# A change to a kernel

A Trainium2 kernel in raw Bass. Each change is traced through the code before it is run; then its result is given, and at the end why.

## The inputs

From the reference program:

~~~python
D_MODEL = 1024
BATCH = 1
SEQ = 1024
DEPTH = 1
GRID_W = 64
MIX_WIDTH = D_MODEL
NA_HEADS = 8
NA_HEAD_DIM = 64
NA_WIDTH = NA_HEADS * NA_HEAD_DIM
NA_WIN_R = 8
NA_WIN_C = 16
NA_QCB = 16
NA_KCB = 32
NA_NCB = GRID_W // NA_QCB
HG_HEADS = 4
HG_DK = 128
HG_DV = 128
HG_FDIM = HG_HEADS * HG_DK
HG_WIDTH = HG_HEADS * HG_DV
HG_CHUNK = 64
D_FF = 4 * D_MODEL
RMS_EPS = 1e-6
SPLIT_SIZES = (NA_WIDTH, NA_WIDTH, NA_WIDTH, HG_FDIM, HG_FDIM, HG_FDIM, HG_WIDTH, HG_WIDTH)
D_IN_PROJ = 3 * NA_WIDTH + 3 * HG_FDIM + 2 * HG_WIDTH
kernel_name = "hybrid_natten_hgrn2_encoder_block"
_drawn_inputs = setup_inputs
def setup_inputs(seed: int = 0) -> dict:
    key = jax.random.key(seed)
    ks = jax.random.split(key, 14)
    f32 = jnp.float32
    nrm = lambda k, shape, s: jax.random.normal(k, shape, f32) * s
    return {
        "x": jax.random.normal(ks[0], (BATCH, SEQ, D_MODEL), f32),
        "w_in": nrm(ks[1], (DEPTH, D_MODEL, D_IN_PROJ), D_MODEL ** -0.5),
        "w_out": nrm(ks[2], (DEPTH, MIX_WIDTH, D_MODEL), MIX_WIDTH ** -0.5),
        "attn_norm_w": 1.0 + nrm(ks[3], (DEPTH, D_MODEL), 0.02),
        "mlp_norm_w": 1.0 + nrm(ks[4], (DEPTH, D_MODEL), 0.02),
        "q_norm_w": 1.0 + nrm(ks[5], (DEPTH, NA_HEAD_DIM), 0.02),
        "k_norm_w": 1.0 + nrm(ks[6], (DEPTH, NA_HEAD_DIM), 0.02),
        "rpb": nrm(ks[7], (DEPTH, NA_HEADS, 2 * NA_WIN_R - 1, 2 * NA_WIN_C - 1), 0.02),
        "hg_norm_w": 1.0 + nrm(ks[8], (DEPTH, HG_DV), 0.02),
        "lb_fwd": 1.0 + nrm(ks[9], (DEPTH + 1, HG_FDIM), 0.1),
        "lb_bwd": 1.0 + nrm(ks[10], (DEPTH + 1, HG_FDIM), 0.1),
        "w_up": nrm(ks[11], (DEPTH, D_MODEL, D_FF), D_MODEL ** -0.5),
        "w_down": nrm(ks[12], (DEPTH, D_FF, D_MODEL), D_FF ** -0.5),
    }
def setup_inputs(seed=0):
    import zlib
    import numpy as np
    out = dict(_drawn_inputs(seed))
    spreads = {}
    factors = {'attn_norm_w': 3.204,
     'mlp_norm_w': 10.432,
     'q_norm_w': 8.0,
     'k_norm_w': 8.0,
     'rpb': 64.0,
     'hg_norm_w': 6.439}
    for name, (base, spread) in spreads.items():
        noise = np.random.default_rng([zlib.crc32(name.encode()), seed]).standard_normal(out[name].shape)
        drawn = base * np.exp(spread * noise) if base else spread * noise
        out[name] = __import__('jax').numpy.asarray(drawn.astype(out[name].dtype))
    for name, factor in factors.items():
        out[name] = (out[name] * factor).astype(out[name].dtype)
    return out
~~~

## The kernel

This version passes the check below. Parts that the changes do not touch are left out, as marked.

~~~python
from contextlib import ExitStack
import numpy as np
import concourse.bass as bass
from concourse import mybir
F32 = mybir.dt.float32
F32R = mybir.dt.float32r
U8 = mybir.dt.uint8
I32 = mybir.dt.int32
ALU = mybir.AluOpType
ACT = mybir.ActivationFunctionType
P = 128
D = 1024
S = 1024
KT = D // P
TT = S // P
HALF = 512
NA_HEADS, NA_DIM = 8, 64
PAIRS = NA_HEADS // 2
GRID = 64
NG, NB = 4, 4
BAND = 32
BAND_START = [0, 8, 24, 32]
# ... lines 23 to 44 left out
GATE_MIN = -41.0
RING, STAGE = 4, 2
# ... lines 47 to 56 left out
SET_BANK = (4, 5, 6, 7, 4, 5, 6, 7, 1, 5, 3, 7, 1, 5, 0, 1, 5, 0, 1, 5, 0, 1, 5, 0, 5, 0, 0, 1)
# ... lines 58 to 60 left out
UP_BANK = {1: 0, 2: 0, 6: 1, 7: 2, 4: 2, 5: 3, 3: 3}
# ... lines 62 to 66 left out
C_Q, C_K, C_V, C_HQ, C_FF, C_FB, C_HV, C_HG = [512 * i for i in range(8)]
M_HG, M_NA = 0, NHALF * P
M_END = M_NA + 3 * BIAS_ROWS * BAND
def shape_tables():
# ... lines 71 to 82 left out
    for k, n in enumerate([0, 1, 3]):
        first = np.clip(16 * n + c - 8, 0, GRID - 16) - BAND_START[n]
# ... lines 85 to 92 left out
def weight_tiles():
    order = [("in", C_V + P * c) for c in range(4)]
    for p in range(PAIRS):
        order += [("in", C_Q + P * p), ("in", C_K + P * p)]
    order += [("in", C_HV + P * c) for c in range(4)]
    for h in range(HG_HEADS):
        order += [("in", c + P * h) for c in (C_FF, C_FB, C_HQ)]
# ... lines 100 to 113 stand in the diff
    for h in range(HG_HEADS):
        u += [(k, h, i) for k in ("ff", "fb", "hq") for i in range(2)]
    u += [("hg", h, i) for h in range(HG_HEADS) for i in range(2)]
    return u
UNITS = proj_units()
# ... lines 119 to 125 stand in the diff
FIRST_HEAD = list(range(UNIT[("ff", 0, 0)], UNIT[("hq", 0, 1)] + 1))
PIECES = 10
_steps = [(u, k) for u in range(UNIT[("hq", 0, 1)] + 1, len(UNITS)) for k in range(KT)]
_totals = [6 * KT, 6 * KT, 7 * KT, 7 * KT]
_counts = [[n * (i + 1) // PIECES - n * i // PIECES for i in range(PIECES)] for n in _totals]
UNIT_STEPS = [[[_steps.pop(0) for _ in range(n)] for n in c] for c in _counts]
assert not _steps
HEAD_UNITS = [[[u for u, k in p if k == KT - 1] for p in head] for head in UNIT_STEPS]
BY_ACT = ("hv", "hq")
HEAD_PARTS = 2 * NHALF
def bank_uses(n, by_act):
    return sum((UNITS[i][0] in BY_ACT) == by_act for i in range(n + 1))
def hybrid_block(nc, x, w_in, w_out, attn_norm_w, mlp_norm_w, q_norm_w, k_norm_w, rpb, hg_norm_w,
                 lb_fwd, lb_bwd, w_up, w_down, tables, masks, out):
    ctx = ExitStack()
    with ctx:
        def sem(name):
            return ctx.enter_context(nc.semaphore(name))
# ... lines 144 to 148 left out
        uT_hi = place("uT_hi", [P, KT, S], F32R)
        uT_lo = place("uT_lo", [P, KT, S], F32R)
        w_hi = place("w_hi", [P, RING, 1024], F32R)
        w_lo = place("w_lo", [P, RING, 1024], F32R)
        stage = place("stage", [P, STAGE, 1024], F32)
        tab = place("tab", [P, 3 * P], F32)
        hg_mask = place("hg_mask", [P, NHALF, P], U8, 1)
        norm_w = place("norm_w", [P, 2, KT], F32)
# ... lines 157 to 168 left out
        one_col = place("one_col", [P, 1], F32)
        work = at[0]
        ident, head_mean, all_mean = tab[:, 0:P], tab[:, P:2 * P], tab[:, 2 * P:3 * P]
        q_tiles = place("q_tiles", [P, 2, 2, NG, NB, P], F32R)
# ... lines 173 to 178 left out
        pT_lo = place("pT_lo", [P, 2, 384], F32R)
        bias = place("bias", [P, BIAS_ROWS, BAND], F32)
        rpb_win = place("rpb_win", [P, 12 * RPB_PITCH], F32)
        na_mask = place("na_mask", [P, 3, BIAS_ROWS, BAND], U8, 1)
# ... lines 183 to 190 stand in the diff
        k_both = place("k_both", [P, S], F32)
        forget = place("forget", [P, 2 * S + 8], F32)
        at[0] = work + TT * 512 * 4 + 4 * S * 4
        near_keys = place("near_keys", [P, 3, S], F32)
        far_keys = place("far_keys", [P, 2, S], F32)
        h_gate = place("h_gate", [P, S], F32)
        tmp = place("tmp", [P, 2, HALF], F32)
        gate_t = place("gate_t", [P, HALF], F32)
# ... lines 199 to 204 left out
        BWD, FWD = 0, 1
# ... lines 206 to 258 left out
        first = int(nc.sbuf_base) + 31 & ~31
# ... lines 260 to 297 left out
        def acc_part(p, t):
            i, half = {0: (0, 0), 1: (1, 1), 2: (0, 1), 3: (0, 1), 4: (1, 1), 5: (0, 0), 6: (1, 0)}[p]
            return acc[i][:, t, HALF * half:HALF * half + HALF]
        A11, S1, S2, S4, S3, A12, A22, A21 = range(8)
        def act_part(j, i):
            return u_tok[:, TT - 1, HALF:D] if (j, i) == (1, A22) else abuf[:, i, :]
        na_back = nc.alloc_sbuf_tensor_at("na_back", [P, PAIRS, S], F32, offset=work + TT * 512 * 4)
        assert max(end_attention + 8192, end_hgrn, end_mlp) <= int(nc.sbuf_usable_end), (
            end_attention, end_hgrn, end_mlp, int(nc.sbuf_usable_end))
        bank = [ctx.enter_context(nc.psum_tensor(f"bank{i}", [P, HALF], F32)) for i in range(8)]
        v_dram = [nc.dram_tensor(f"v_dram{i}", [S, 512], F32).ap() for i in range(2)]
        na_dram = nc.dram_tensor("na_dram", [PAIRS * P, S], F32).ap()
        h_dram = nc.dram_tensor("h_dram", [S, D], F32).ap()
        a_dram = nc.dram_tensor("a_dram", [UPS * 7 * P, HALF], F32).ap()
        tab_load = sem("tab_load")
        norm_load = sem("norm_load")
# ... lines 314 to 319 stand in the diff
        dve_own = sem("dve_own")
        sq_done = sem("sq_done")
        u_ready = sem("u_ready")
        uT_done = sem("uT_done")
        uT_act = sem("uT_act")
        uT_dve = sem("uT_dve")
        proj_done = sem("proj_done")
        act_freed = sem("act_freed")
        dve_freed = sem("dve_freed")
        unit_act = sem("unit_act")
# ... lines 330 to 333 left out
        v_stored = [sem(f"v_stored{i}") for i in range(2)]
# ... lines 335 to 415 left out
        cleared = sem("cleared")
# ... lines 417 to 429 left out
        FIRST_QK = UNIT[("q", 0, 0)]
        heads = (slice(0, 64), slice(64, 128))
        def freed(n):
            by_act = UNITS[n][0] in BY_ACT
            return (act_freed if by_act else dve_freed), bank_uses(n, by_act)
# ... lines 435 to 438 left out
        def qk_count(n):
            return sum({"q": 4, "k": 1}[UNITS[i][0]] for i in range(FIRST_QK, n + 1))
# ... lines 441 to 449 left out
            eng.wait_ge(na_store, 16 * PAIRS)
            eng.wait_ge(pv_done, NG * STEPS)
        def out_bank(i, bank0):
# ... lines 453 to 458 stand in the diff
            return q_tiles[heads[h], p % 2, part, g, :, 64 * h:64 * h + 64].rearrange("p n (r c) -> p r n c", c=16)
        def q_source(g2, h):
            return qk_t[heads[h], 2, 256 * g2:256 * g2 + 256].rearrange("p (r n c) -> p r n c", n=NB, c=16)
# ... lines 462 to 467 left out
        def _(sp):
            x_v = x.rearrange("b (t p) d -> p (b t) d", p=P)
            def load_x(t):
                sp.dma_start(x_tok[:, t, :], x_v[:, t, :]).then_inc(x_load[t], 16)
            def load_parameters():
                with nc.allow_non_contiguous_dma(reason="small parameter vectors"):
# ... lines 474 to 477 left out
                    for i, src in enumerate((lb_fwd, lb_bwd)):
                        for r in range(2):
                            sp.dma_start(lb_raw[:, i, r, :], src[r].rearrange("(h d) -> d h", d=P)).then_inc(c_load, 16)
            w_in_v = w_in.rearrange("o (k p) n -> p (o k) n", p=P)
# ... lines 482 to 485 left out
            def load_bias_window(p):
                if p >= 1:
                    sp.wait_ge(bias_done, 9 * p)
                for h in range(2):
                    for r in range(4):
                        src = rpb[2 * p + h, :, 3 - r:15 - r, :].rearrange("c r v -> c (r v)")
                        sp.dma_start(rpb_win[64 * h + 16 * r:64 * h + 16 * r + 16, :], src).then_inc(rpb_load, 16)
            def load_band(s):
# ... lines 494 to 496 left out
                for i, dst in enumerate((v_hi, v_lo)):
                    for r in range(4):
                        src = v_dram[i].rearrange("(g r c) e -> r c g e", r=4, c=GRID)[
# ... lines 500 to 520 stand in the diff
                    if (s + 1) % NB == 0 and (s + 1) // NB < PAIRS:
                        load_bias_window((s + 1) // NB)
                    load_band(s)
                if n == N_IN + RING:
# ... lines 525 to 527 left out
                    sp.wait_ge(decayed, key_step(HG_HEADS - 1, 0))
                    sp.wait_ge(na_store, 16 * PAIRS)
                    sp.dma_start(na_back[:, :, :], na_dram.rearrange("(f p) s -> p f s", p=P)).then_inc(na_load, 16)
                if n == N_IN + RING + 1:
# ... lines 532 to 539 stand in the diff
                                 w_in_v[:, :, where:where + P]).then_inc(w_load[n % STAGE], 16)
                else:
                    sp.dma_start(dst, w_out_v[where]).then_inc(w_load[n % STAGE], 16)
            def load_up(j):
                for f in range(2):
                    if j == 0:
                        sp.wait_ge(w_split, 2 * (N_TILES - 1 + f))
# ... lines 547 to 551 left out
                    sp.dma_start(up_raw(j, f).rearrange("p (k c) -> p k c", k=KT),
# ... lines 553 to 622 left out
                for t in range(4):
                    sp.wait_ge(summed, 28 * (DOWNS - 1) + 4 * (5 + i) + t + 1)
                    sp.dma_start(out_v[4 * i + t], acc[i][:, t, :]).then_inc(out_store, 16)
            sp.wait_ge(h_store, 16 * TT)
# ... lines 627 to 634 stand in the diff
            def split(i, loaded, used, turn):
                pool.wait_ge(w_load[i % STAGE], loaded)
                if used is not None:
                    pool.wait_ge(w_used, used)
                pool.tensor_tensor(w_hi[:, i, :], stage[:, i % STAGE, :],
                                   one_col[:, 0:1].to_broadcast([P, 1024]), ALU.mult).then_inc(w_split, 1)
                pool.wait_ge(w_split, turn + 1)
# ... lines 642 to 657 stand in the diff
                else:
                    pool.wait_ge(proj_done, len(UNITS))
                    hi, lo = w_late[:, n % 2, 0, :], w_late[:, n % 2, 1, :]
                pool.tensor_tensor(hi, stage[:, n % STAGE, :], one_col[:, 0:1].to_broadcast([P, 1024]),
                                   ALU.mult).then_inc(w_split, 1)
                pool.wait_ge(w_split, 2 * n + 1)
                pool.tensor_tensor(lo, stage[:, n % STAGE, :], hi.bitcast(F32), ALU.subtract).then_inc(w_split, 1)
            def up_lo(n):
                pool.wait_ge(x_hi, n + 1)
                pool.tensor_tensor(ring_part(w_lo, n), up_operand(*UP_SEQ[n]), ring_part(w_hi, n).bitcast(F32), ALU.subtract).then_inc(x_lo, 1)
            def token_sums(t):
                pool.wait_ge(u_ready, TT + 4 + t + 1)
                pool.wait_ge(y_turned, 4)
                low, high = u_tok[:, t, 0:HALF], u_tok[:, 4 + t, 0:HALF]
                pool.tensor_tensor(low, high, low, ALU.subtract).then_inc(t13_sum, 1)
                pool.wait_ge(t13_sum, 2 * t + 1)
                pool.tensor_tensor(high, u_tok[:, 4 + t, HALF:D], high, ALU.subtract).then_inc(t13_sum, 1)
# ... lines 675 to 683 left out
            for m in range(SLOTS):
                pool.wait_ge(b_hi, m + 1)
                pool.tensor_tensor(split_of(m, 1), a_raw[:, m % 4, :, :], split_of(m, 0).bitcast(F32),
                                   ALU.subtract).then_inc(b_lo, 1)
        @block.scalar
        def _(act):
            own = [0]
            def step(ins):
                ins.then_inc(act_own, 1)
                own[0] += 1
# ... lines 694 to 700 stand in the diff
                step(act.activation(rstd[:, norm, t:t + 1], ssq[:, norm, t:t + 1], ACT.Ln,
# ... lines 702 to 712 stand in the diff
                cols = slice(part * HALF, part * HALF + HALF)
                if kind in ("v", "hv", "hq"):
                    act.wait_ge(proj_done, n + 1)
# ... lines 716 to 725 stand in the diff
                        act.wait_ge(score_done, NG * NB * (PAIRS - 1))
                    act.activation(h_v[:, part, 256 * what:256 * what + 256], b[:, 0:256], ACT.Copy).then_inc(act_freed, 1)
                elif kind == "hq":
                    if what:
                        act.wait_ge(q_ready, 2 * what)
                        act.wait_ge(*level_done(what - 1, 0, 1))
                    act.activation(h_q[:, cols], b[:, :], ACT.Copy).then_inc(act_freed, 1)
                elif kind in ("ff", "fb"):
                    d = {"ff": FWD, "fb": BWD}[kind]
                    act.wait_ge(*freed(n))
                    step(act.activation(gate_t[:, :], gate_t[:, :], ACT.Exp, scale=-1.0))
                    step(act.activation(gate_t[:, :], gate_t[:, :], ACT.Ln, bias=one_col[:, 0:1]))
                    step(act.activation(gate_t[:, :], gate_t[:, :], ACT.Exp, scale=-1.0))
                    if what >= 2:
                        act.wait_ge(kT_done, 4 * (what - 1))
                    if what:
                        act.wait_ge(*level_done(what - 1, 1, 1))
                        act.wait_ge(*queries_moved(what - 1, 0, 1))
                        act.wait_ge(far_moved, key_step(what - 1, 0))
                        act.wait_ge(decayed, key_step(what - 1, 0))
                    for odd in range(2):
                        dst = (far(what) if odd == (d == FWD) else near(0))[:, cols]
                        act.activation(dst[:, odd::2], gate_t[:, odd::2], ACT.Identity,
                                       scale=lb_neg[:, 1 - d, what:what + 1],
                                       bias=lb_rest[:, 1 - d, what:what + 1]).then_inc(unit_act, 1)
                    act.activation(forget_of(d)[:, cols], gate_t[:, :], ACT.Identity,
                                   scale=lb_rest[:, 1 - d, what:what + 1],
                                   bias=lb[:, 1 - d, what:what + 1]).then_inc(unit_act, 1)
# ... lines 754 to 769 left out
            def qk_hi(n):
                kind, p, part = UNITS[n]
# ... lines 772 to 874 left out
            def keep_p1(j):
# ... lines 876 to 878 left out
                act.activation(s1[:, j % 2, :], bank[4 * (j % 2)][:, :], ACT.Copy).then_inc(p1_kept, 1)
# ... lines 880 to 894 left out
            def down_weights(m):
# ... lines 896 to 902 left out
                act.activation(down_slot(w_hi, m), down_operand(m), ACT.Copy).then_inc(v_hi_done, 1)
            def down_acts(m):
                act.wait_ge(b_raw[m % 4], 16 * (m // 4 + 1))
                if m < 4:
                    act.wait_ge(up_used, UP_AT[(UPS - 1, 1 if m < 2 else 6)] + 1)
                else:
# ... lines 909 to 929 stand in the diff
                qk_square(n)
                qk_root(n)
                qk_hi(n)
            qk_square(BEFORE - 2)
            for s in range(-2, STEPS):
                qk = BEFORE + s if -2 <= s <= 9 else None
# ... lines 936 to 940 left out
                values = [UNIT[("hv", 0, 0)] + i for i in VALUE_UNITS.get(s, ())]
# ... lines 942 to 1059 left out
        def _(dve):
            own = [0]
            def step(ins):
                ins.then_inc(dve_own, 1)
                own[0] += 1
                dve.wait_ge(dve_own, own[0])
            def normalise_tokens(norm, t):
                dve.wait_ge(sq_done, TT * norm + t + 1)
                if norm == 0:
                    dve.tensor_scalar(x_tok[:, t, :], x_tok[:, t, :], rstd[:, 0, t:t + 1], None, ALU.mult).then_inc(u_ready, 1)
                else:
                    dve.wait_ge(row_load, 16)
                    dve.scalar_tensor_tensor(u_tok[:, t, :], resid[:, t, :], rstd[:, 1, t:t + 1], w_row[:, :],
                                             ALU.mult, ALU.mult).then_inc(u_ready, 1)
            def take_set(g):
                dve.wait_ge(y_hi, g + 1)
                if SETS[g // 4] == 3:
                    dve.wait_ge(h_store, 16 * TT)
# ... lines 1078 to 1093 stand in the diff
                if kind in ("ff", "fb", "hg"):
                    dve.wait_ge(proj_done, n + 1)
                    dve.wait_ge(unit_act, act_hands(n))
                    if UNITS[n - 1][0] == "hg":
                        dve.wait_ge(*freed(n - 1))
                    ins = dve.tensor_scalar(gate_t[:, :], bank[n % 2][:, :], GATE_MIN, None, ALU.max)
                    if kind == "hg":
                        ins.then_inc(unit_dve, 1)
                    else:
                        ins.then_inc(dve_freed, 1)
            def gated_part(h, part):
                n = 2 * h + part
                cols = slice(part * HALF, part * HALF + HALF)
                dve.wait_ge(o_norm, n + 1)
                dve.wait_ge(*freed(UNIT[("hg", h, part)]))
                y = mixer_tile(PAIRS + h)[:, 4 * part:4 * part + 4, :]
                dve.tensor_tensor(y, y, h_gate[:, cols].rearrange("p (c i) -> p c i", i=P), ALU.mult).then_inc(y_done, 1)
            def finish_gate(n):
                kind, what, part = UNITS[n]
                cols = slice(part * HALF, part * HALF + HALF)
                if kind == "hg":
                    dve.wait_ge(unit_act, act_hands(n) + 1)
                    if what:
                        dve.wait_ge(y_done, 2 * what - 1 + part)
                    dve.tensor_tensor(h_gate[:, cols], bank[n % 2][:, :], gate_t[:, :], ALU.mult).then_inc(dve_freed, 1)
                    if what < HG_HEADS - 1:
                        gated_part(what, part)
            def qk_product(n):
                c = "qk".index(UNITS[n][0])
                dve.wait_ge(unit_act, act_hands(n) + 1)
# ... lines 1124 to 1127 left out
            def qk_lo(n):
                kind, p, part = UNITS[n]
                dve.wait_ge(*freed(n))
                dve.wait_ge(unit_act, act_hands(n + 1))
                if kind == "k":
                    cols = slice(part * HALF, part * HALF + HALF)
# ... lines 1134 to 1226 left out
            def chain_states(h):
# ... lines 1228 to 1230 left out
                for d in range(2):
                    for j in range(2):
                        chunks = (((0, 1, 2, 3), (4, 5, 6)), ((7, 6, 5, 4), (3, 2, 1)))[d][j]
                        dve.wait_ge(upd_done, 4 * h + 2 * d + j + 1)
                        for k, c in enumerate(chunks):
                            src = bank[4 + 2 * d + j][:, P * k:P * k + P]
                            dst = state[:, d, c - d, :]
                            if c == (0, 7)[d]:
                                ins = dve.tensor_copy(dst, src)
                            else:
                                last = state[:, d, c - 1 if d == 0 else c, :]
                                ins = dve.scalar_tensor_tensor(dst, last, chunk_decay(1 - d, c), src, ALU.mult, ALU.add)
                            if k < len(chunks) - 1:
                                step(ins)
                        ins.then_inc(st_done, 1)
                        dve.wait_ge(st_done, 4 * h + 2 * d + j + 1)
            def head_result(h):
                for part in range(2):
# ... lines 1249 to 1251 left out
                    dve.scalar_tensor_tensor(y, bank[6 + part][:, :].rearrange("p (c i) -> p c i", i=P), gnorm[:, 0:1],
                                             tmp[:, part, :].rearrange("p (c i) -> p c i", i=P),
                                             ALU.mult, ALU.mult).then_inc(o_norm, 1)
            def mixer_lo(b):
                for f in range(FBLK):
                    k = FBLK * b + f
                    dve.wait_ge(m_hi, k + 1)
                    hi, lo, src = mixed[b][:, 0, f, :], mixed[b][:, 1, f, :], mixer_tile(k)
                    if b >= 2:
                        hi, lo = (a.rearrange("p (c i) -> p c i", i=P) for a in (hi, lo))
# ... lines 1262 to 1282 stand in the diff
            dve.wait_ge(lb_exp, 1)
            step(dve.tensor_scalar(lb[:, :, :], lb[:, :, :], BIG, 1.0, ALU.min, ALU.add))
            step(dve.reciprocal(lb[:, :, :], lb[:, :, :]))
            step(dve.tensor_scalar(lb_rest[:, :, :], lb[:, :, :], -1.0, 1.0, ALU.mult, ALU.add))
            step(dve.tensor_scalar(lb_neg[:, :, :], lb[:, :, :], 1.0, None, ALU.subtract))
            dve.tensor_scalar(qk_w[:, 0:1], qk_w[:, 0:1], -float(NA_DIM) ** -0.5, None, ALU.mult).then_inc(params, 1)
            dve.wait_ge(params, 1)
            for n in range(FIRST_QK, BEFORE - 2):
                qk_product(n)
                qk_lo(n)
            for s in range(-2, STEPS + 1):
                qk = BEFORE + s if -2 <= s <= 9 else None
# ... lines 1295 to 1496 left out
        def _(pe):
            def product(dst, a, b, first=True, last=True, skip=False):
                pe.matmul(dst, a[0], b[0], start=first, stop=False, skip_group_check=skip)
                pe.matmul(dst, a[0], b[1], start=False, stop=False, skip_group_check=skip)
# ... lines 1501 to 1515 stand in the diff
                if p in (1, 2):
                    pe.wait_ge(u_ready, TT + 4)
                elif p == 3:
                    pe.wait_ge(u_ready, TT + 8)
# ... lines 1520 to 1533 left out
                    pe.wait_ge(added, 48)
                for t in range(4):
                    at_ = col + P * k
                    ins = pe.transpose(bank[SET_BANK[g]][:, P * t:P * t + P], u_tok[:, t0 + t, at_:at_ + P], ident)
# ... lines 1538 to 1554 stand in the diff
                        w = [t[:, r:r + 2, P * k:P * k + P] for t in ring]
                        dst = b[:, 0:256]
                        first = pe.matmul(dst, a[0], w[0], start=k == 0, stop=False)
                        if k == 0 and done:
                            first.then_inc(w_used, done)
                        pe.matmul(dst, a[0], w[1], start=False, stop=False)
                        ins = pe.matmul(dst, a[1], w[0], start=False, stop=k == KT - 1)
# ... lines 1562 to 1568 stand in the diff
                        u = [t[:, k, part * HALF:part * HALF + HALF] for t in uT]
                        first = pe.matmul(b[:, :], w[0], u[0], start=k == 0, stop=False)
                        if k == 0 and done:
                            first.then_inc(w_used, done)
                        pe.matmul(b[:, :], w[0], u[1], start=False, stop=False)
                        ins = pe.matmul(b[:, :], w[1], u[0], start=False, stop=k == KT - 1)
                if ks[-1] == KT - 1:
                    ins.then_inc(proj_done, 1)
            def take_steps(steps):
                for n in sorted({n for n, _ in steps}):
                    projection(n, [k for m, k in steps if m == n])
            def qk_average(n):
                pe.wait_ge(qk_sq, n - FIRST_QK + 1)
                if n > FIRST_QK:
                    pe.wait_ge(unit_act, act_hands(n - 1) + 1)
                pe.matmul(bank[7][:, :], head_mean, qk_t[:, 0, :], start=True, stop=True).then_inc(qk_mean, 1)
            def score_tiles(s, groups):
# ... lines 1586 to 1589 left out
                for g in groups:
# ... lines 1591 to 1594 left out
                    cols = slice(BAND_START[n], BAND_START[n] + BAND)
# ... lines 1596 to 1598 left out
            def transpose_probs(s, kg):
# ... lines 1600 to 1603 left out
                for j, g in enumerate(KG_GROUPS[kg]):
                    at = TILE_OFF[g] + P * (kg - KG0[g])
                    ins = pe.transpose(bank[4 + i % 2][:, P * j:P * j + P], probs[:, s % 2, at:at + P], ident)
# ... lines 1607 to 1620 left out
            def level(h, i):
                for cg in range(2):
# ... lines 1623 to 1637 left out
                    for c in range(4 * cg, 4 * cg + 4):
# ... lines 1639 to 1642 left out
                        ins = pe.matmul(bank[2 + cg][:, P * (c % 4):P * (c % 4) + P], k, q, start=True, stop=True)
                    ins.then_inc(lev_done, 1)
            def chunk_products(h, share):
# ... lines 1646 to 1648 left out
                for d in range(2):
# ... lines 1650 to 1653 left out
                    else:
                        pe.wait_ge(mix_done, 2 * STEPS)
                        pe.wait_ge(unit_act, act_hands(UNIT[("hv", 0, 0)]))
                    for cg in range(2):
                        for c in range(4 * cg, 4 * cg + 4):
                            ins = pe.transpose(bank[4 + 2 * d + cg][:, P * (c % 4):P * (c % 4) + P],
                                               chunk((near(NHALF), far(h))[d], c), ident)
                        ins.then_inc(kT_done, 1)
                for d in range(2):
                    share(2 * d)
                    pe.wait_ge(kT_act, 4 * h + 2 * d + 2)
                    for j in range(2):
                        for k, c in enumerate((((0, 1, 2, 3), (4, 5, 6)), ((7, 6, 5, 4), (3, 2, 1)))[d][j]):
                            ins = pe.matmul(bank[4 + 2 * d + j][:, P * k:P * k + P], chunk(k_tok, c),
                                            h_v[:, c, P * h:P * h + P], start=True, stop=True)
                        ins.then_inc(upd_done, 1)
                    share(2 * d + 1)
            def head_outputs(h):
# ... lines 1672 to 1674 left out
                for part in range(2):
                    for c in range(4 * part, 4 * part + 4):
                        dst = bank[6 + part][:, P * (c % 4):P * (c % 4) + P]
                        pe.matmul(dst, h_v[:, c, P * h:P * h + P], scores[:, c, :], start=True, stop=False)
                        if c >= 1:
                            ins = pe.matmul(dst, state[:, 0, c - 1, :], chunk(query_of(FWD), c), start=False, stop=c == 7)
                        if c <= 6:
                            ins = pe.matmul(dst, state[:, 1, c, :], chunk(query_of(BWD), c), start=False, stop=True)
                    ins.then_inc(o_done, 1)
            def head_means(h):
                for part in range(2):
# ... lines 1686 to 1697 stand in the diff
                projection(n, range(2, KT))
            for s in range(-2, STEPS):
                def share(i):
                    if s in STEP_UNIT:
                        projection(STEP_UNIT[s], range(2 * i, 2 * i + 2))
                    for j in VALUE_UNITS.get(s, ())[i:i + 1]:
                        projection(UNIT[("hv", 0, 0)] + j)
# ... lines 1705 to 1708 left out
                if -2 <= s <= 9:
                    qk_average(BEFORE + s)
# ... lines 1711 to 1741 left out
            def add_product(i, blocks, finished, free):
                t, half = divmod(i, 2)
# ... lines 1744 to 1849 left out
~~~

## The check

Each version is built for the chip and then run in the instruction-level simulator with its race detector on. The run must end, and the outputs must be finite and agree with the reference within bounds. A version can fail by a data race, a semaphore race, a deadlock, NaN or inf, wrong values, a read of memory that it has not written, or a refusal by the build. The simulator fills memory that was never written with NaN and refuses most reads of bytes that still belong to an earlier tile.

## Change 1, to the kernel above

~~~diff
--- before.py
+++ after.py
@@ -100,14 +100,13 @@
     order += [("in", C_HG + P * h) for h in range(HG_HEADS)]
     order += [("out", k) for k in range(KT)]
     return order
-UT_AFTER = {1: (8, 9, 10, 11), 2: (12, 13, 14, 15)}
-UT_SPREAD = {(0, 3): (8, 9, 10, 11), (1, 1): (12, 13, 14, 15)}
-UT_TAKEN = [(8, 9, 10, 11), (12, 13, 14, 15), (), ()]
+V_LOADS = ((0, 1), (1, 2), (2, 4), (4, 6), (6, 8))
+T_PAIRS = TT // 2
 TILES = weight_tiles()
 N_IN = 32
 N_TILES = len(TILES)
 def proj_units():
-    u = [("v", c, t) for c in range(2) for t in range(TT)]
+    u = [("v", 0, t) for t in range(TT)]
     for p in range(PAIRS):
         u += [("q", p, 0), ("q", p, 1), ("k", p, 0), ("k", p, 1)]
     u += [("hv", c, t) for c in range(2) for t in range(TT)]
@@ -119,7 +118,7 @@
 UNIT = {u: n for n, u in enumerate(UNITS)}
 TILE_OF = {("in", c): n for n, (k, c) in enumerate(TILES) if k == "in"}
 COL = {"q": C_Q, "k": C_K, "ff": C_FF, "fb": C_FB, "hq": C_HQ, "hg": C_HG}
-BEFORE = 16 + 6
+BEFORE = TT + 6
 STEP_UNIT = {s: BEFORE + 1 + s for s in range(-2, 9)}
 VALUE_UNITS = {10: (0, 1, 2), 11: (3, 4, 5), 12: (6, 7, 8), 13: (9, 10, 11), 14: (12, 13), 15: (14, 15)}
 BANDS_BEFORE = {14: (2, 3, 4), 15: (5, 6), 16: (7, 8), 17: (9, 10, 11), 18: (12, 13, 14), 19: (15,)}
@@ -183,8 +182,10 @@
         qk_t = place("qk_t", [P, 3, HALF], F32)
         mix_na = place("mix_na", [P, S], F32)
         end_attention = at[0]
-        vs = nc.alloc_sbuf_tensor_at("vs", [P, 2, 2, 256], F32, offset=end_attention)
+        vs = nc.alloc_sbuf_tensor_at("vs", [P, 2, 2, HALF], F32, offset=end_attention)
         x_tok = nc.alloc_sbuf_tensor_at("x_tok", [P, TT, D], F32, offset=work)
+        raw_v = nc.alloc_sbuf_tensor_at("raw_v", [P, 4, HALF], F32, offset=work + TT * D * 4)
+        sq_scratch = nc.alloc_sbuf_tensor_at("sq_scratch", [P, D], F32, offset=work + TT * D * 4 + 8192)
         at[0] = work
         h_v = place("h_v", [P, TT, 512], F32)
         h_q = place("h_q", [P, S], F32)
@@ -314,6 +315,9 @@
         c_load = sem("c_load")
         x_load = [sem(f"x_load{t}") for t in range(TT)]
         w_load = [sem(f"w_load{i}") for i in range(STAGE)]
+        v_w_load = [sem(f"v_w_load{i}") for i in range(len(V_LOADS))]
+        v_w_hi = sem("v_w_hi")
+        v_w_first = sem("v_w_first")
         w_split = sem("w_split")
         w_used = sem("w_used")
         act_own = sem("act_own")
@@ -453,6 +457,14 @@
             return bank[bank0 + (i + 2) % 4]
         def uT_bank(n):
             return bank[4 + n % 4]
+        def v_weight(t, k):
+            return t[:, k // 2, HALF * (k % 2):HALF * (k % 2) + HALF]
+        def v_raw_weight(k):
+            return v_weight(stage, k) if k < 4 else raw_v[:, k - 4, :]
+        def v_bank(t):
+            return bank[t % 4]
+        def turned(g, k):
+            return bank[4 + k % 4][:, 256 * (k // 4):256 * (k // 4) + 256]
         def mixer_tile(k):
             return na_back[:, k, :] if k < PAIRS else h_v[:, :, P * (k - PAIRS):P * (k - PAIRS) + P]
         def q_place(part, p, g, h):
@@ -500,21 +512,31 @@
                             r, BAND_START[n]:BAND_START[n] + BAND, :, P * p:P * p + P]
                         sp.dma_start(dst[32 * r:32 * r + 32, s % 2, :, :].bitcast(F32), src).then_inc(v_load[s % 2], 16)
             w_up_v = w_up.rearrange("o (k p) n -> p (o k) n", p=P)
-            for t in range(4):
+            def load_v_weights(i):
+                a, b = V_LOADS[i]
+                dst = stage[:, :, :].rearrange("p s (k c) -> p (s k) c", c=HALF)[:, a:b, :] if b <= 4 else raw_v[:, a - 4:b - 4, :]
+                sp.dma_start(dst, w_in_v[:, a:b, C_V:C_V + HALF]).then_inc(v_w_load[i], 16)
+            load_x(0)
+            load_v_weights(0)
+            sp.dma_start(tab[:, :], tables).then_inc(tab_load, 16)
+            load_x(1)
+            load_v_weights(1)
+            load_v_weights(2)
+            load_v_weights(3)
+            load_x(2)
+            load_x(3)
+            load_v_weights(4)
+            for t in range(4, TT):
                 load_x(t)
-            sp.dma_start(tab[:, :], tables).then_inc(tab_load, 16)
             for n, (kind, where) in enumerate(TILES):
-                if n == 2:
-                    with nc.allow_non_contiguous_dma(reason="small parameter vector"):
-                        sp.dma_start(norm_w[:, 0, :], attn_norm_w.rearrange("o (k p) -> p (o k)", p=P)).then_inc(norm_load, 16)
-                    for t in range(4, TT):
-                        load_x(t)
+                if n < 4:
+                    continue
                 if n == 4:
                     load_parameters()
                     load_bias_window(0)
                 if n == 10:
                     for i in range(2):
-                        sp.wait_ge(v_stored[i], 32 * 8)
+                        sp.wait_ge(v_stored[i], 32 * 4)
                     load_band(0)
                     load_band(1)
                 for s in BANDS_BEFORE.get(n, ()):
@@ -532,8 +554,7 @@
                     sp.wait_ge(o_done, 2 * HG_HEADS)
                     for t in range(TT):
                         sp.dma_start(resid[:, t, :], x_v[:, t, :]).then_inc(resid_load[t], 16)
-                if n >= STAGE:
-                    sp.wait_ge(w_split, 2 * (n - STAGE + 1))
+                sp.wait_ge(w_split, 2 * (n - 3) if n < 6 else 2 * (n - STAGE + 1))
                 dst = stage[:, n % STAGE, :]
                 if kind == "in":
                     sp.dma_start(dst.rearrange("p (k c) -> p k c", k=KT),
@@ -627,8 +648,8 @@
             for i in range(7):
                 sp.wait_ge(a_store[i], 16 * UPS)
             sp.wait_ge(out_store, 16 * TT)
-            sp.wait_ge(v_stored[0], 32 * 8)
-            sp.wait_ge(v_stored[1], 32 * 8)
+            sp.wait_ge(v_stored[0], 32 * 4)
+            sp.wait_ge(v_stored[1], 32 * 4)
             sp.wait_ge(na_store, 16 * PAIRS)
         @block.gpsimd
         def _(pool):
@@ -642,16 +663,23 @@
                 pool.tensor_tensor(w_lo[:, i, :], stage[:, i % STAGE, :], w_hi[:, i, :].bitcast(F32),
                                    ALU.subtract).then_inc(w_split, 1)
             pool.wait_ge(ready_cols, 2)
-            for i in range(RING):
-                split(i, 16 * (i // STAGE + 1), None, 2 * i)
+            for k in range(KT):
+                hi = v_weight(w_hi, k)
+                if k == 0:
+                    pool.wait_ge(v_w_load[0], 16)
+                    pool.tensor_tensor(hi, v_raw_weight(k), one_col[:, 0:1].to_broadcast([P, HALF]), ALU.mult).then_inc(v_w_first, 1)
+                    pool.wait_ge(v_w_first, 1)
+                else:
+                    pool.wait_ge(v_w_hi, k)
+                pool.tensor_tensor(v_weight(w_lo, k), v_raw_weight(k), hi.bitcast(F32), ALU.subtract).then_inc(w_split, 1)
             def split_turns(first, end):
                 with pool.Fori(first, end, 1) as r:
                     for i in range(RING):
-                        split(i, r * (16 * RING // STAGE) + 16 * (i // STAGE + 1),
+                        split(i, r * (16 * RING // STAGE) + 16 * (i // STAGE + 1) - 32,
                               r * RING + (i + 1 - RING), r * (2 * RING) + 2 * i)
             split_turns(1, N_TILES // RING - 1)
             for n in range(N_TILES - 4, N_TILES):
-                pool.wait_ge(w_load[n % STAGE], 16 * (n // STAGE + 1))
+                pool.wait_ge(w_load[n % STAGE], 16 * (n // STAGE - 1))
                 if n < N_TILES - 2:
                     pool.wait_ge(w_used, n + 1 - RING)
                     hi, lo = w_hi[:, n % RING, :], w_lo[:, n % RING, :]
@@ -694,7 +722,7 @@
                 act.wait_ge(act_own, own[0])
             def rms(norm, t):
                 if norm == 0:
-                    src, scratch = x_tok, vs[:, :, :, :].rearrange("p a b c -> p (a b c)")
+                    src, scratch = x_tok, sq_scratch[:, :]
                 else:
                     src, scratch = resid, u_tok[:, t, :]
                 step(act.activation(scratch, src[:, t, :], ACT.Square, accum_out=ssq[:, norm, t:t + 1]))
@@ -702,11 +730,15 @@
                                     scale=1.0 / D, bias=eps_col[:, 0:1]))
                 act.activation(rstd[:, norm, t:t + 1], rstd[:, norm, t:t + 1], ACT.Exp,
                                scale=-0.5).then_inc(sq_done, 1)
-            def take_uT(norm, n):
-                k, half = n % KT, n // KT
-                act.wait_ge(uT_done, norm * 16 + n + 1)
-                act.activation(uT_hi[:, k, half * HALF:half * HALF + HALF], uT_bank(n)[:, :], ACT.Copy,
-                               scale=norm_w[:, norm, k:k + 1]).then_inc(uT_act, 1)
+            def take_uT(g, k):
+                act.wait_ge(uT_done, 4 * g + k % 4 + 1)
+                if k >= 4:
+                    act.wait_ge(uT_dve, KT * g + k - 3)
+                act.activation(uT_hi[:, k, 256 * g:256 * g + 256], turned(g, k), ACT.Copy,
+                               scale=norm_w[:, 0, k:k + 1]).then_inc(uT_act, 1)
+            def v_weights(k):
+                act.wait_ge(v_w_load[next(i for i, (a, b) in enumerate(V_LOADS) if a <= k < b)], 16)
+                act.activation(v_weight(w_hi, k), v_raw_weight(k), ACT.Copy).then_inc(v_w_hi, 1)
             def unit(n):
                 kind, what, part = UNITS[n]
                 b = bank[n % 2]
@@ -716,10 +748,10 @@
                 if kind == "v":
                     if n >= 2:
                         act.wait_ge(v_stored[n % 2], 32 * (n // 2))
-                    act.activation(vs[:, n % 2, 0, :].bitcast(F32R), b[:, 0:256], ACT.Copy).then_inc(unit_act, 1)
+                    act.activation(vs[:, n % 2, 0, :].bitcast(F32R), v_bank(n)[:, :], ACT.Copy).then_inc(unit_act, 1)
                     act.wait_ge(*freed(n))
                     for i in range(2):
-                        act.dma_start(v_dram[i][P * part:P * part + P, 256 * what:256 * what + 256],
+                        act.dma_start(v_dram[i][P * part:P * part + P, :],
                                       vs[:, n % 2, i, :]).then_inc(v_stored[n % 2], 16)
                 elif kind == "hv":
                     if (what, part) == (0, 0):
@@ -909,21 +941,33 @@
                     act.wait_ge(down_used, m - 3)
                 act.activation(split_of(m, 0), a_raw[:, m % 4, :, :], ACT.Copy).then_inc(b_hi, 1)
             act.preload_act_table_set("natural_log_exp_and_others")
+            with nc.allow_non_contiguous_dma(reason="small parameter vector"):
+                act.dma_start(norm_w[:, 0, :], attn_norm_w.rearrange("o (k p) -> p (o k)", p=P)).then_inc(norm_load, 16)
             act.wait_ge(ready_cols, 2)
-            for t in range(TT):
-                if t == 4:
-                    act.wait_ge(norm_load, 16)
-                    for n in range(KT):
-                        take_uT(0, n)
+            for t in range(2):
                 act.wait_ge(x_load[t], 16)
                 rms(0, t)
+            v_weights(1)
+            act.wait_ge(norm_load, 16)
+            for k in range(KT):
+                take_uT(0, k)
+                if k % 2:
+                    v_weights(2 + k // 2)
+            v_weights(6)
+            v_weights(7)
+            for g in range(1, T_PAIRS):
+                for t in (2 * g, 2 * g + 1):
+                    act.wait_ge(x_load[t], 16)
+                    rms(0, t)
+                for k in range(KT):
+                    take_uT(g, k)
+                unit(2 * g - 2)
+                unit(2 * g - 1)
             for dst, a, b in ((na_mask[:, :, :, :].rearrange("p s r c -> p (s r c)"), M_NA, M_END),
                               (hg_mask[:, :, :].rearrange("p l i -> p (l i)"), M_HG, M_NA)):
                 act.dma_start(dst.bitcast(I32), masks[:, a // 4:b // 4]).then_inc(mask_load, 16)
-            for n in range(FIRST_QK):
-                unit(n)
-                for i in UT_AFTER.get(n, ()):
-                    take_uT(0, i)
+            unit(TT - 2)
+            unit(TT - 1)
             act.wait_ge(lb_diff, 1)
             act.activation(lb[:, :, :], lb[:, :, :], ACT.Exp).then_inc(lb_exp, 1)
             for n in range(FIRST_QK, BEFORE - 2):
@@ -1078,16 +1122,14 @@
                 p, k = SETS[g // 4], g % 4
                 dve.tensor_tensor(set_part(p, 1, k), bank[SET_BANK[g]][:, :], set_part(p, 0, k).bitcast(F32),
                                   ALU.subtract).then_inc(y_lo, 1)
-            def take_uT(norm, n):
-                k, half = n % KT, n // KT
-                dve.wait_ge(uT_act, 16 * norm + n + 1)
-                cols = slice(half * HALF, half * HALF + HALF)
-                dve.scalar_tensor_tensor(uT_lo[:, k, cols], uT_bank(n)[:, :], norm_w[:, norm, k:k + 1],
+            def take_uT(g, k):
+                dve.wait_ge(uT_act, KT * g + k + 1)
+                cols = slice(256 * g, 256 * g + 256)
+                dve.scalar_tensor_tensor(uT_lo[:, k, cols], turned(g, k), norm_w[:, 0, k:k + 1],
                                          uT_hi[:, k, cols].bitcast(F32), ALU.mult, ALU.subtract).then_inc(uT_dve, 1)
             def value_lo(n):
-                b = bank[n % 2]
                 dve.wait_ge(unit_act, act_hands(n) + 1)
-                dve.tensor_tensor(vs[:, n % 2, 1, :].bitcast(F32R), b[:, 0:256], vs[:, n % 2, 0, :],
+                dve.tensor_tensor(vs[:, n % 2, 1, :].bitcast(F32R), v_bank(n)[:, :], vs[:, n % 2, 0, :],
                                   ALU.subtract).then_inc(dve_freed, 1)
             def clamp_gate(n):
                 kind = UNITS[n][0]
@@ -1262,21 +1304,21 @@
                     dve.tensor_tensor(lo, src, hi.bitcast(F32), ALU.subtract).then_inc(m_lo, 1)
             dve.memset(eps_col[:, :], EPS).then_inc(ready_cols, 1)
             dve.memset(one_col[:, :], 1.0).then_inc(ready_cols, 1)
-            for t in range(TT):
-                if t == 4:
+            for g in range(T_PAIRS):
+                for t in (2 * g, 2 * g + 1):
+                    normalise_tokens(0, t)
+                if g == 0:
                     dve.wait_ge(norm_load, 16)
-                    for n in range(KT):
-                        take_uT(0, n)
-                normalise_tokens(0, t)
-            for n in range(FIRST_QK):
-                value_lo(n)
-                for i in UT_AFTER.get(n, ()):
-                    take_uT(0, i)
-                if n == 6:
-                    dve.wait_ge(uT_done, 16)
-                    dve.memset(q_tiles[:, 0, :, :, :, :].bitcast(F32), 0.0).then_inc(cleared, 1)
-                if n == 8:
-                    dve.memset(q_tiles[:, 1, :, :, :, :].bitcast(F32), 0.0).then_inc(cleared, 1)
+                for k in range(KT):
+                    take_uT(g, k)
+                if g:
+                    value_lo(2 * g - 2)
+                    value_lo(2 * g - 1)
+            dve.wait_ge(uT_done, 16)
+            dve.memset(q_tiles[:, 0, :, :, :, :].bitcast(F32), 0.0).then_inc(cleared, 1)
+            value_lo(TT - 2)
+            value_lo(TT - 1)
+            dve.memset(q_tiles[:, 1, :, :, :, :].bitcast(F32), 0.0).then_inc(cleared, 1)
             dve.wait_ge(mask_load, 32)
             dve.wait_ge(c_load, CONSTS)
             dve.tensor_tensor(lb[:, :, :], lb_raw[:, :, 1, :], lb_raw[:, :, 0, :], ALU.subtract).then_inc(lb_diff, 1)
@@ -1501,15 +1543,34 @@
                 return pe.matmul(dst, a[1], b[0], start=False, stop=last, skip_group_check=skip)
             ring = (w_hi, w_lo)
             uT = (uT_hi, uT_lo)
-            def transpose_tokens(n):
-                k, half = n % KT, n // KT
-                b = uT_bank(n)
-                if n >= 4:
-                    pe.wait_ge(uT_dve, n - 3)
-                pe.wait_ge(u_ready, 4 * half + 4)
-                for t in range(4):
-                    ins = pe.transpose(b[:, P * t:P * t + P], x_tok[:, 4 * half + t, P * k:P * k + P], ident)
-                ins.then_inc(uT_done, 1)
+            def transpose_tokens(g):
+                for t in range(2):
+                    pe.wait_ge(u_ready, 2 * g + t + 1)
+                    for k in (0, 4, 1, 5, 2, 6, 3, 7):
+                        if g and t == 0 and k < 4:
+                            pe.wait_ge(uT_dve, KT * (g - 1) + k + 5)
+                        ins = pe.transpose(turned(g, k)[:, P * t:P * t + P], x_tok[:, 2 * g + t, P * k:P * k + P], ident)
+                        if t and k >= 4:
+                            ins.then_inc(uT_done, 1)
+            def value_pair(g):
+                for t in (2 * g, 2 * g + 1):
+                    if t >= 4:
+                        pe.wait_ge(*freed(t - 4))
+                for k in range(KT):
+                    pe.wait_ge(w_split, k + 1)
+                    pe.wait_ge(uT_dve, KT * g + k + 1)
+                    for t in (2 * g, 2 * g + 1):
+                        a = [x_[:, k, P * t:P * t + P] for x_ in uT]
+                        w = [v_weight(x_, k) for x_ in ring]
+                        first = pe.matmul(v_bank(t)[:, :], a[0], w[0], start=k == 0, stop=False)
+                        if (g, t % 2) == (T_PAIRS - 1, 0) and k in (2, 4, 6):
+                            first.then_inc(w_used, 1)
+                        pe.matmul(v_bank(t)[:, :], a[0], w[1], start=False, stop=False)
+                        ins = pe.matmul(v_bank(t)[:, :], a[1], w[0], start=False, stop=k == KT - 1)
+                        if k == KT - 1:
+                            ins.then_inc(proj_done, 1)
+                    if k == (6 if g == 0 else 5) and g + 1 < T_PAIRS:
+                        transpose_tokens(g + 1)
             def turn_set(g):
                 p, k = SETS[g // 4], g % 4
                 t0, col = {1: (0, 0), 2: (0, HALF), 7: (4, 0), 5: (0, 0), 3: (4, HALF), 6: (0, 0), 4: (0, HALF)}[p]
@@ -1538,17 +1599,19 @@
                 ins.then_inc(y_turned, 1)
             def projection(n, ks=range(KT)):
                 kind, what, part = UNITS[n]
-                if n >= 2 and ks[0] == 0:
-                    pe.wait_ge(*freed(n - 2))
+                if ks[0] == 0:
+                    pe.wait_ge(*freed(n - 4 if n < TT + 2 else n - 2))
                 b = bank[n % 2]
                 done = 0
-                if n:
-                    k1, _, p1 = UNITS[n - 1]
-                    done = 2 * (p1 == TT - 1) if k1 in ("v", "hv") else int(p1 == 1)
-                if kind in ("v", "hv"):
-                    tile = TILE_OF[("in", (C_V if kind == "v" else C_HV) + 256 * what)]
+                k1, _, p1 = UNITS[n - 1]
+                if k1 == "hv":
+                    done = 2 * (p1 == TT - 1)
+                else:
+                    done = int(k1 == "v" or p1 == 1)
+                if kind == "hv":
+                    tile = TILE_OF[("in", C_HV + 256 * what)]
                     pe.wait_ge(w_split, 2 * (tile + 2))
-                    pe.wait_ge(uT_dve, 8 if part < 4 else 16)
+                    pe.wait_ge(uT_dve, 32)
                     r = tile % RING
                     for k in ks:
                         a = [t[:, k, P * part:P * part + P] for t in uT]
@@ -1562,7 +1625,7 @@
                 else:
                     tile = TILE_OF[("in", COL[kind] + P * what)]
                     pe.wait_ge(w_split, 2 * (tile + 1))
-                    pe.wait_ge(uT_dve, 16)
+                    pe.wait_ge(uT_dve, 32)
                     r = tile % RING
                     for k in ks:
                         w = [t[:, r, P * k:P * k + P] for t in ring]
@@ -1686,12 +1749,10 @@
                     pe.wait_ge(o_sq, 2 * h + part + 1)
                     pe.matmul(bank[4 + part][:, :], all_mean, tmp[:, part, :], start=True, stop=True).then_inc(o_mean, 1)
             pe.wait_ge(tab_load, 16)
-            for n in range(KT):
-                transpose_tokens(n)
-            for n in range(FIRST_QK + 1):
-                projection(n)
-                for i in UT_AFTER.get(n, ()):
-                    transpose_tokens(i)
+            transpose_tokens(0)
+            for g in range(T_PAIRS):
+                value_pair(g)
+            projection(FIRST_QK)
             for n in range(FIRST_QK + 1, BEFORE - 1):
                 projection(n, range(2))
                 qk_average(n - 1)
~~~

### Trace

1. Hunks in order.
- Constants: `UT_*` tables go, `V_LOADS` and `T_PAIRS` = 4 come; "v" units drop from 16 to 8; `BEFORE` = 14.
- Buffers: `vs` grows to [P,2,2,512]; `raw_v` sits at work+32768 (8192 bytes), `sq_scratch` at work+40960 (4096 bytes).
- Semaphores: `v_w_load` (5), `v_w_hi`, `v_w_first`.
- Helpers: `v_weight`, `v_raw_weight`, `v_bank` (banks 0-3), `turned` (halves of banks 4-7).
- SP: new opening load order, tiles 0-3 skipped, `v_stored` counts 32*4, new `w_split` wait.
- Pool: eight v pieces split, `w_load` counts less 32.
- ACT: scratch, `take_uT`, `v_weights`, full-width units, `norm_w` load, new opening loop.
- DVE: `take_uT`, `value_lo`, opening loop, clears.
- PE: `transpose_tokens(g)`, `value_pair`, and `projection`'s waits and `done`.

2. Unit numbering. `FIRST_QK` falls from 16 to 8, both even, so `bank[n % 2]` keeps its parity. `BEFORE` = 8+6 keeps the same offset from `FIRST_QK`. `_steps` starts at `UNIT[("hq", 0, 1)] + 1`, so its total does not depend on the v count. `act_hands` is left out; the forecast cannot test its body, only that it is called by unit number.

3. Space. `vs` is 2*2*512*4 = 8192 bytes at `end_attention`, and the assertion includes `end_attention + 8192`. `q_tiles` starts at `work` and takes 2*2*4*4*128*4 = 32768 bytes, exactly `x_tok`. `raw_v` and `sq_scratch` therefore cover the 12288 bytes after `q_tiles`.

4. Can an early load hit those bytes? SP now meets `load_bias_window(0)` at n=4 without a preceding split wait. `rpb_win` follows `pT_lo` (3072 bytes), `bias` and the omitted placements. `load_band` indexes `v_hi` and `v_lo` as two slots of 4x128 floats, 4096 bytes each; their placements and the key tiles' are not printed. If they lie in the omitted lines, `rpb_win` is clear of the range with `pT_hi` or one key tile more. No printed line shows an overlap. Before the first `load_band`, at n=10, SP waits `v_stored[i], 32 * 4`, which follows every v projection and hence every raw read.

5. Weight loads. `V_LOADS` pieces 0, 1 and 2-3 land in `stage` viewed as four 512-wide pieces; 4-5 and 6-7 land in `raw_v[:, 0:2]` and `[:, 2:4]`. Each has its own semaphore at 16. `v_raw_weight(k)` addresses the same bytes.

6. Pool against ACT. Pool writes hi 0 and waits `v_w_first` 1. For k≥1 it waits `v_w_hi, k`; ACT issues `v_weights` as 1, then 2, 3, 4, 5 after odd k of `take_uT(0, k)`, then 6, 7. The k-th increment is piece k, so raw and hi are both ready. Each lo increments `w_split`; total 8 = 2*RING, as later turns assume (`r * (2 * RING) + 2 * i` is 8 at r=1).

7. Stage reuse. Tile 4 waits `w_split` 2: pieces 0 and 1, the whole of slot 0. Tile 5 waits 4: slot 1. Tile 6 waits 10, tile 7 waits 12: splits of tiles 4 and 5. ACT's stage reads precede pool's lo through `v_w_hi`. Pool's load counts at r=1 are 16, 16, 32, 32; at r=2, 48 first, which tiles 4, 6 and 8 supply. Late tile 36 waits 16*17 = 272: loads 4, 6, ..., 36 are 17. Consistent.

8. Ring reuse. Tile 4 needs `w_used` 1, tile 7 needs 4. In `value_pair(3)` the first matmul of t=6 at k=2, 4, 6 increments once each; by then both tokens have used pieces 0-1, 2-3, 4-5 and MATMULs complete in program order, as the Trainium skill's TensorE page states. The fourth comes from `projection(8)` with `done = int(k1 == "v" or ...)` = 1. That matmul itself needs tile 4, which needs only 1, so no cycle. Unit 9 gives 0, unit 10 gives 1: the fifth, right for tile 8.

9. Do the transposes collide in PSUM? For each g, PE writes t=0 then t=1 in the order 0,4,1,5,2,6,3,7, incrementing `uT_done` at t=1, k=4..7. When bank 4 is signalled, both its halves are final. ACT waits 4g+k%4+1. For k≥4 ACT also waits `uT_dve` 8g+k-3, which is DVE finishing k-4 in the same bank, so ACT and DVE never read one bank together. DVE reads k after `uT_act` 8g+k+1. The next PE round waits `KT * (g - 1) + k + 5`, DVE finishing k+4. At g=1, k=0 that is 5; at g=3, k=3 it is 24. The PSUM page makes same-bank read pairs a collision; these waits exclude it.

10. Value banks. Tokens 0,1 use banks 0,1; 2,3 use 2,3; token 4 waits `freed(0)`, count 1 of `dve_freed`. Two accumulation groups are open together, in distinct banks, each with `start` only at k=0; transposes sit in banks 4-7. ACT copies `v_bank(n)`, DVE subtracts after `unit_act`. Units 8 and 9 reuse banks 0 and 1, last held by tokens 4 and 5: waits `freed(4)` and `freed(5)`. Unit 10 waits `freed(8)`. Banks 2 and 3 are next used after q and k work that follows `value_lo(7)` on DVE, as far as printed.

11. Is there a cycle in the opening? PE at g=0, k=6 enters `transpose_tokens(1)`, needing `u_ready` 3. DVE normalises token 2 after `take_uT(0, 7)`; ACT runs `rms(0, 2)` after `v_weights(7)`. Neither needs k=7 of PE. ACT then takes g=1, and `unit(0)` needs `proj_done` 1, given once PE finishes k=7. DVE does `value_lo(0)` and `(1)` after its g=1 takes, matching ACT. At g=1, k=5 PE needs `u_ready` 5: DVE token 4 after `value_lo(1)`, ACT `rms(0, 4)` after `unit(1)`, whose projection ended before. g=2 repeats this with `u_ready` 7 and `value_lo(3)`. At the end, units 6 and 7 wait on `value_pair(3)`, which needs `freed(2)`, `freed(3)`, done in DVE's g=2 trip. No cycle.

12. The clears. DVE's memset of `q_tiles` overwrites `x_tok` after `uT_done` 16 = 4*4, the last transpose. `norm_w` is loaded from ACT's queue, and both readers wait `norm_load` 16.

13. Stores. `vs[:, n % 2]` is rewritten after `v_stored[n % 2]` reaches 32*(n//2); each unit adds two 16s, so the wait is for the whole sum. Each parity has four units: 128 in all. `v_dram` rows are written at full 512 width, so every byte that `load_band` reads has a writer.

14. Legality. The moving operand is 512 fp32 wide, one bank; Pool touches only SBUF; DVE's take has one PSUM tensor input. `projection` waits `uT_dve` 32 = 4*8, all columns written.

15. Weighing. No fault follows from the printed lines. The riskiest access is the shared banks 4-7, closed by ACT's `uT_dve, KT * g + k - 3` and PE's `k + 5`. What remains is the unprinted layout after `q_tiles` and unprinted fixed counts. The forecast is that it passes.

Verdict before the run: it passes the check (chance of passing: 85 in 100).

### Result

The version passed the check. It also gave the right result on a Trainium2 chip.

## Why change 1 passed

A near version failed with a data race:

~~~text
PsumBankConflict: PSUM bank conflict (core 0): DVE READ(bank4) and the earlier Activation READ(bank4) both use PSUM bank 4, partitions 0-31, and nothing orders them: the earlier instruction is Activation instruction #10 and engine DVE is only synchronized with Activation instructions through #9.
Prior Instruction I-1432 : ACT Activation wait:S[uT_done]>=1 out=[dt.float32r@uT_hi_49_set+1024:[[8192, 128], [1, 256]]] in=[dt.float32@bank4_set+256:[[512, 128], [1, 256]], 0, dt.float32@norm_w_56_set+1:[[16, 128], [1, 1]], 0] func=ActivationFunctionType.Copy  update:S[uT_act]++1
[cut]
~~~

From that version to this one:

~~~diff
--- before.py
+++ after.py
@@ -465,5 +465,5 @@
             return bank[t % 4]
         def turned(g, k):
-            return bank[4 + k // 2][:, 256 * (k % 2):256 * (k % 2) + 256]
+            return bank[4 + k % 4][:, 256 * (k // 4):256 * (k // 4) + 256]
         def mixer_tile(k):
             return na_back[:, k, :] if k < PAIRS else h_v[:, :, P * (k - PAIRS):P * (k - PAIRS) + P]
@@ -732,5 +732,7 @@
                                scale=-0.5).then_inc(sq_done, 1)
             def take_uT(g, k):
-                act.wait_ge(uT_done, 4 * g + k // 2 + 1)
+                act.wait_ge(uT_done, 4 * g + k % 4 + 1)
+                if k >= 4:
+                    act.wait_ge(uT_dve, KT * g + k - 3)
                 act.activation(uT_hi[:, k, 256 * g:256 * g + 256], turned(g, k), ACT.Copy,
                                scale=norm_w[:, 0, k:k + 1]).then_inc(uT_act, 1)
@@ -1545,9 +1547,9 @@
                 for t in range(2):
                     pe.wait_ge(u_ready, 2 * g + t + 1)
-                    for k in range(KT):
-                        if g and t == 0 and k % 2 == 0:
-                            pe.wait_ge(uT_dve, KT * (g - 1) + k + 2)
+                    for k in (0, 4, 1, 5, 2, 6, 3, 7):
+                        if g and t == 0 and k < 4:
+                            pe.wait_ge(uT_dve, KT * (g - 1) + k + 5)
                         ins = pe.transpose(turned(g, k)[:, P * t:P * t + P], x_tok[:, 2 * g + t, P * k:P * k + P], ident)
-                        if t and k % 2:
+                        if t and k >= 4:
                             ins.then_inc(uT_done, 1)
             def value_pair(g):
~~~

The tightest place is the turned tokens. Each 512-column bank holds two 256-column halves, and ACT and DVE both read every half: ACT copies to `uT_hi`, DVE forms `uT_lo`. DVE may start k after `uT_act` reaches `KT * g + k + 1`, while ACT moves on.

In the near version `bank[4 + k // 2]` put k=0 and k=1 in bank 4. The message shows ACT reading `bank4_set+256` into `uT_hi` at +1024, which is k=1, with wait `uT_done` >= 1. DVE's read of bank 4 is ordered only through ACT #9, so it is likely `take_uT(0, 0)`; its instruction id is cut.

Here `4 + k % 4` makes k and k+4 bank partners. Before k>=4, ACT executes `act.wait_ge(uT_dve, KT * g + k - 3)`, which is DVE's completion of k-4. DVE reads k=4 only after ACT's k=4 copy. PE's `uT_dve, KT * (g - 1) + k + 5` holds the next round until DVE finishes partner k+4. `uT_done` is raised at t=1, k>=4, when both halves are written.

The deciding rule is in the message and the PSUM skill page: two engines may not access one bank and quadrant unordered, even for two reads of disjoint columns.

The trace in hindsight. The forecast was right. Step 9 decided it: it named the ACT-DVE read pair and the exact waits that separate them. The recounts agree: `uT_dve` 5 at g=1, k=0 and 24 at g=3, k=3; `w_split` 2, 4, 10, 12 for tiles 4 to 7; 17 loads for 272; 128 per `v_stored`. Step 4's layout after `q_tiles`, step 2's `act_hands` and step 10's later use of banks 2 and 3 rested on left-out lines. The simulator pass settles those doubts for the check, and the separate chip run gave the right result. The near version on a chip: not run.

To carry over. When two PSUM tiles share a bank and quadrant and two engines each read every tile, check that the first engine's read of the second tile and the other engine's read of the first are ordered, here by ACT's wait for DVE. Disjoint columns and read-only access do not excuse it.
